# A change to a kernel

A Trainium2 kernel in raw Bass. Each change is traced through the code before it is run; then its result is given, and at the end why.

## The inputs

From the reference program:

~~~python
D_MODEL = 1024
BATCH = 1
SEQ = 256
DEPTH = 1
CHUNK = 64
Q_BLOCK = 128
TOKEN_BLOCK = 128
EPS = 1e-6
SB_HEADS = 8
SB_HEAD_DIM = 64
SB_WIDTH = SB_HEADS * SB_HEAD_DIM
MLA_HEADS = 8
MLA_NOPE_DIM = 64
MLA_ROPE_DIM = 32
MLA_QK_DIM = MLA_NOPE_DIM + MLA_ROPE_DIM
MLA_V_DIM = 64
MLA_Q_RANK = 384
MLA_KV_RANK = 256
MLA_WIDTH = MLA_HEADS * MLA_V_DIM
ROPE_THETA = 10000.0
MIX_WIDTH = SB_WIDTH + MLA_WIDTH
IN_SPLITS = (SB_WIDTH, 2 * SB_WIDTH, 3 * SB_WIDTH,
             3 * SB_WIDTH + MLA_Q_RANK,
             3 * SB_WIDTH + MLA_Q_RANK + MLA_KV_RANK)
IN_PROJ_WIDTH = 3 * SB_WIDTH + MLA_Q_RANK + MLA_KV_RANK + MLA_ROPE_DIM
PEER_HEADS = 8
PEER_N_KEYS = 128
PEER_N_EXPERTS = PEER_N_KEYS * PEER_N_KEYS
PEER_KEY_DIM = 256
PEER_HALF_DIM = PEER_KEY_DIM // 2
PEER_TOPK = 16
DEPTH_2 = 2
GRID_W = 64
CTX_LEN = 256
FOURIER_WIDTH = D_MODEL // 4
FOURIER_GROUPS = 4
FOURIER_GROUP_DIM = FOURIER_WIDTH // FOURIER_GROUPS
DIFF_WIDTH = D_MODEL - FOURIER_WIDTH
def setup_inputs(seed=0):
    out = dict(first_inputs(seed))
    for name, value in second_inputs(seed + 1).items():
        if name != "x":
            out[name + "_2"] = value
    return out
def setup_inputs(seed=0):
    import zlib
    import numpy as np
    out = dict(_drawn_inputs(seed))
    spreads = {}
    factors = {'cq_norm': 5.559,
     'ckv_norm': 3.715,
     'q_norm': 4.879,
     'k_norm': 4.94,
     'sb_out_norm': 4.996,
     'mla_out_norm': 5.003,
     'ffn_norm': 8.0,
     'peer_w_q': 4.932,
     'peer_sub_keys': 4.917,
     'peer_u': 5.431,
     'peer_v': 4.919,
     'mix_norm_g_2': 2.792,
     'ev_lambda_q2_2': 8.0,
     'ev_lambda_k2_2': 8.0,
     'ev_subln_g_2': 25.98,
     'od_pw1_b_2': 43.292,
     'od_dw_b_2': 34.499,
     'od_ln_g_2': 91.336,
     'od_ln_b_2': 200.0,
     'od_pw2_b_2': 156.907,
     'ada_b_2': 3.474,
     'ffn_norm_g_2': 8.0,
     'ev_lambda_q1_2': 6.025,
     'ev_lambda_k1_2': 3.77}
    for name, (base, spread) in spreads.items():
        noise = np.random.default_rng([zlib.crc32(name.encode()), seed]).standard_normal(out[name].shape)
        drawn = base * np.exp(spread * noise) if base else spread * noise
        out[name] = __import__('jax').numpy.asarray(drawn.astype(out[name].dtype))
    for name, factor in factors.items():
        out[name] = (out[name] * factor).astype(out[name].dtype)
    return out
~~~

## The kernel

This version passes the check below. Parts that the changes do not touch are left out, as marked.

~~~python
from contextlib import ExitStack
import numpy as np
import concourse.bass as bass
from concourse import mybir
ALU = mybir.AluOpType
ACT = mybir.ActivationFunctionType
F32 = mybir.dt.float32
F32R = mybir.dt.float32r
I32 = mybir.dt.int32
U32 = mybir.dt.uint32
AX = mybir.AxisListType
P = 128
T = 256
# ... lines 14 to 20 left out
ATT = 3 * P
NKEY, TOPK, PH = 128, 16, 8
J = 128
# ... lines 24 to 28 left out
CONV = 31
# ... lines 30 to 37 left out
NB = 4
LAMBDA_INIT = 0.2
FF_PEEL, FF_UNROLL, FF_LOOPS = 3, 4, 4
GB = 4
ROUND = 12582912.0
ADA_U = 32
# ... lines 44 to 53 left out
    for layer in range(2):
# ... lines 55 to 76 left out
def conv_order():
    order = [("pw1", c) for c in range(PE_CONV[0] + 3)]
    for c in PE_CONV[:-1]:
        order += [("rep", c)] + ([("pw1", c + 3)] if c + 3 < KC else [])
        if c > PE_CONV[0]:
            order.append(("conv", c - 1))
    return order + [("rep", PE_CONV[-1]), ("conv", PE_CONV[-2]), ("mean", 0), ("conv", PE_CONV[-1])]
def plan_groups():
    uq, ukv = ([(what, tb, hf) for hf in range(2) for tb in range(TB)] for what in ("uq", "ukv"))
# ... lines 86 to 97 stand in the diff
            g.append(("s", one))
        if i == H1 + 3:
            g.append(("norm", 3))
# ... lines 101 to 105 left out
    g += [("uw", c) for c in range(UT, J)]
# ... lines 107 to 124 left out
TILES = plan_tiles()
GROUPS = plan_groups()
TILE_NO = {name: n for n, name in enumerate(TILES)}
GROUP_NO = {name: n for n, name in enumerate(GROUPS)}
assert len(TILE_NO) == len(TILES) and len(GROUP_NO) == len(GROUPS)
# ... lines 130 to 132 left out
def squares_before(k):
    return sum((n + 1) // 2 for n in NORM_CHUNKS[:k])
BY_POOL = ("in", "pq", "u", "ek", "ev", "eq", "ef", "pw1", "a", "b")
# ... lines 136 to 143 stand in the diff
    return sum(by_pool(t) for t in TILES[:n])
def dve_no(n):
    return split_no(n) - pool_no(n)
# ... lines 147 to 150 left out
LAST_TILE |= {("uw", c): TILE_NO["u", c] for c in range(UT, J)}
# ... lines 152 to 178 left out
def build(nc, d):
    with ExitStack() as ctx:
        def sb(name, shape, dt=F32):
            return ctx.enter_context(nc.sbuf_tensor(name, shape, dt))
        def sem(name):
            return ctx.enter_context(nc.semaphore(name))
# ... lines 185 to 207 left out
        rT = sb("rT", [P, 4, T])
# ... lines 209 to 215 left out
        acc_all = ctx.enter_context(nc.psum_tensor("acc_all", [P, 2048], F32))
        acc = [acc_all[:, 512 * i:512 * (i + 1)] for i in range(4)]
# ... lines 218 to 222 left out
        ident, iota = con("ident"), con("iota")
        ntri, nones, mask = con("ntri"), con("nones"), con("mask")
        def cut(spec, base=0):
# ... lines 226 to 244 left out
        two = {k: a1[k].rearrange("p (b n) -> p b n", b=2) for k in ("az", "sp", "spm", "dd", "la", "pa", "E", "PT")}
# ... lines 246 to 269 left out
        oneA = sq[:, 0:2 * GB * P].rearrange("p (b g n) -> p b g n", b=2, g=GB)
        oneB = sq[:, 1024:1024 + 2 * GB * P].rearrange("p (b g n) -> p b g n", b=2, g=GB)
# ... lines 272 to 311 left out
        high_ready = sem("high_ready")
        low_by_pool, low_by_dve = sem("low_by_pool"), sem("low_by_dve")
        tile_used = sem("tile_used")
# ... lines 315 to 320 stand in the diff
        wo_first = sem("wo_first")
        pair_done = sem("pair_done")
        c_high, c_low = sem("c_high"), sem("c_low")
# ... lines 324 to 357 left out
        rows_by_dve, rows_by_act, rows_by_pool = sem("rows_by_dve"), sem("rows_by_act"), sem("rows_by_pool")
        distances = sem("distances")
        ada_used = sem("ada_used")
# ... lines 361 to 376 left out
        mo_done, mo_moved = sem("mo_done"), sem("mo_moved")
# ... lines 378 to 386 left out
        def used(eng, n, it=None, per=0):
            eng.wait_ge(tile_used, at(it, per, split_no, n + 1))
        def split_high(n, it=None, per=0):
# ... lines 390 to 395 left out
        def split_low(eng, n, it=None, per=0):
            q = split_no(n)
            eng.wait_ge(high_ready, at(it, per, split_no, n) + 1)
            if q >= 2:
                eng.wait_ge(tile_used, at(it, per, split_no, n) - 1)
            mine = low_by_pool if by_pool(TILES[n]) else low_by_dve
            eng.tensor_tensor(wl[:, q % 2, :], ring[:, n % NS, :], wh[:, q % 2, :], ALU.subtract)\
                .then_inc(mine, 1)
        def low_ready(eng, n, it=None, per=0):
# ... lines 405 to 410 left out
        def full(eng, name):
            b = GROUP_NO[name] % NB
            if name in LAST_TILE:
                used(eng, LAST_TILE[name])
            else:
                eng.wait_ge(bank_full[b], bank_fills(name))
            return psr[b]
        def drains(ins, name):
            return ins.then_inc(bank_drained[GROUP_NO[name] % NB], 1)
        def drained(eng, name):
            b, u = use(GROUP_NO[name], NB)
            eng.wait_ge(bank_drained[b], u + 1)
# ... lines 423 to 425 left out
        def up_no(layer, f, it=None):
# ... lines 427 to 433 left out
            def do(self, ins):
                ins.then_inc(self.s, 1)
                self.n += 1
                self.eng.wait_ge(self.s, self.n)
# ... lines 438 to 448 left out
        def _(sp):
# ... lines 450 to 453 left out
            def released(n, it=None, per=0):
                kind, c = TILES[n][0:2]
# ... lines 456 to 486 left out
            def load_ada(m, it=None):
                if m >= 2:
                    sp.wait_ge(ada_used, m - 1 if it is None else it * 2 + (m - 1))
# ... lines 490 to 497 left out
            while n < len(TILES):
                kind = TILES[n][0]
# ... lines 500 to 515 left out
                elif kind == "v" and TILES[n][1] == NS:
                    full(sp, ("g", T // GB - 1))
                    load_ada(ADA_U)
                    load_ada(ADA_U + 1)
                    count = J // NS - 1
                    with sp.Fori(0, count) as it:
                        load_both(n, ADA_U + 2, it)
                    n += NS * count
                elif kind == "a" and TILES[n][2] == FF_PEEL:
                    with sp.Fori(0, FF_LOOPS) as it:
                        for i in range(3 * FF_UNROLL):
                            load(n + i, it, 3 * FF_UNROLL)
                    n += 3 * FF_UNROLL * FF_LOOPS
                else:
                    load(n)
# ... lines 531 to 536 left out
        def _(pe):
            mm = nc.tensor.matmul
            g_at = [0]
            def bank(name):
                assert GROUPS[g_at[0]] == name, (GROUPS[g_at[0]], name)
                b, u = use(g_at[0], NB)
                g_at[0] += 1
                if u:
                    pe.wait_ge(bank_drained[b], u)
                return psr[b]
            def fills(ins, name):
                ins.then_inc(bank_full[GROUP_NO[name] % NB], 1)
# ... lines 549 to 560 left out
            def raw_product(n, out, width, start=True, sums=None, turn=0):
# ... lines 562 to 565 left out
                for k in range(KC):
                    if sums is not None and k % 2 == 0:
                        pe.wait_ge(squares, squares_before(sums) + k // 2 + 1)
                        for c in (k, k + 1):
                            last = mm(ps[:, 0:T], ones, sq[:, c * T:(c + 1) * T], start=(c == 0), stop=(c == KC - 1),
                                      skip_group_check=True)
# ... lines 572 to 579 left out
                for k in range(KC):
                    last = mm(out[:, 0:cols], wl[:, b, k * P:(k + 1) * P], raw_h[:, k, 0:cols], start=False, stop=True,
                              skip_group_check=True)
# ... lines 583 to 594 left out
            def split_product(n, products, starts=(), low_first=False, it=None, per=0, turn=None, weights_move=False,
                              release=True):
                b = split_no(n) % 2
                def one(out, w, a, start=False, stop=False):
# ... lines 599 to 626 left out
            def split_tokens(tiles, width, blocks):
                at_k, starts = 0, range(0)
                for n in tiles:
                    per = SLOT // width
                    if n == tiles[0]:
                        first = {}
# ... lines 633 to 701 left out
            banks = [bank(("in", 4 + tb)) for tb in range(TB)]
# ... lines 703 to 705 left out
            def scores(hd):
                r, c = 64 * (hd % 2), hd // 2
                ps = bank(("z", hd))
# ... lines 709 to 731 stand in the diff
                    log_sums(one)
                if new is not None:
                    if new == 0:
                        pe.wait_ge(qk_ready, 2)
                    ps = bank(("qkT", new))
# ... lines 737 to 741 left out
                if one is not None:
                    ps = bank(("s", one))
                    drained(pe, ("qkT", one))
# ... lines 745 to 747 left out
                if three is not None:
                    if three % 2 == 0 and three:
                        pe.wait_ge(o_moved, three // 2)
                    pe.wait_ge(sb_probs, three + 1)
                    if three == 0:
                        drained(pe, ("in", 4))
                        drained(pe, ("in", 5))
                    outputs(acc[1], lambda tb: sbv[:, tb, 64 * three:64 * three + 64], two["pa"][:, three % 2, :], three)\
                        .then_inc(o_done, 1)
# ... lines 757 to 763 stand in the diff
            def output_half(ps, n, k0):
                w = tile("wo", n).rearrange("p (k n) -> p k n", k=4)
                for m in range(2):
                    for k in range(4):
                        last = mm(ps[:, m * T:(m + 1) * T], w[:, k, m * P:(m + 1) * P], mixed[:, k0 + k, :],
                                  start=(k0 + m + k == 0), stop=(k0 + k == 7), skip_group_check=True)
# ... lines 770 to 830 left out
            for c in range(T // GB):
                ps = bank(("g", c))
                pe.wait_ge(rows_by_dve, c + 1)
# ... lines 834 to 840 left out
            def expert_out(it=None, first=False):
                for j in range(KC):
# ... lines 843 to 846 left out
                    def products(act_part, weights, start=False, stop=False):
                        for tb in range(TB):
                            for half in range(2):
                                last = mm(sums[2 * tb + half][:, :], act_part[:, j, tb * P:(tb + 1) * P],
                                          weights[:, w, half * 512:(half + 1) * 512], start=start, stop=stop,
                                          skip_group_check=True)
# ... lines 853 to 878 left out
            k0 = bank(("k", 0))
# ... lines 880 to 920 left out
            for what, i in diff_order():
                hd, tb = i // 2, i % 2
# ... lines 923 to 944 left out
                else:
                    pe.wait_ge(o2_moved, i + 1)
                    for tb in range(TB):
                        n = 2 * (2 * i + tb)
                        last = mm(acc[3][:, n:n + 2], osq[:, i, tb * P:(tb + 1) * P], ones[:, 0:2], start=True, stop=True,
                                  skip_group_check=True)
# ... lines 951 to 1012 left out
            def packed_conv(c):
# ... lines 1014 to 1016 left out
                for k in range(TAPG):
                    for b in range(4):
                        last = mm(ps[32 * b:32 * b + 32, 0:T], diag[:, n, k, 32 * b:32 * b + 32],
                                  rep[:, n % 2, b, 4 * k:4 * k + T], start=(k == 0), stop=(k == TAPG - 1),
                                  skip_group_check=True)
# ... lines 1022 to 1053 left out
        def _(act):
            st = Steps(act, act_step)
            A = nc.scalar.activation
            def norm(k, src, n, waits, prev=None, piece_ready=None, gain=None, shift=None, first=None, first_at=0, second_at=2):
# ... lines 1058 to 1062 left out
                if shift is not None:
                    A(raw_h[:, :, T:T + 1], shift.unsqueeze(2), ACT.Copy).then_inc(shift_high, 1)
# ... lines 1065 to 1086 left out
            def rootof(k):
                if k >= BY_LOGS:
# ... lines 1089 to 1093 left out
                    else:
                        drains(log, ("norm", k))
# ... lines 1096 to 1118 left out
            def silu_and_lambda():
# ... lines 1120 to 1122 left out
                drains(A(small[:, 2:4], ps[:, 0:2], ACT.Exp), ("lam",))
# ... lines 1124 to 1139 left out
            def latent_ready(what):
                for hf in range(2):
                    for tb in range(TB):
# ... lines 1143 to 1150 left out
                        drains(ins, (what, tb, hf))
# ... lines 1152 to 1155 left out
            for c in IN_ORDER:
# ... lines 1157 to 1178 left out
                drains(ins, ("in", c))
# ... lines 1180 to 1190 left out
                elif c == 0:
                    rootof(2)
                    latent_ready("uq")
                elif c == 1:
                    latent_ready("ukv")
# ... lines 1196 to 1208 stand in the diff
                        if n == 0:
# ... lines 1210 to 1220 stand in the diff
                    if new >= 2:
                        act.wait_ge(fails, new - 1)
                    az = two["az"][:, b, :]
# ... lines 1224 to 1229 stand in the diff
                if three is not None and three % 2:
                    act.wait_ge(o_done, three + 1)
                    A(sbT[:, three // 2, :], acc[1][:, 0:T], ACT.Copy).then_inc(o_moved, 1)
                if three == H1 - 1:
                    act.wait_ge(o_moved, H1 // 2)
                    norm(3, sbT[:, :, :], 4, [], prev=("norm", 2))
                if four is not None and four % 2:
                    act.wait_ge(mo_done, four + 1)
                    A(mlaT[:, four // 2, :], acc[3][:, 0:T], ACT.Copy).then_inc(mo_moved, 1)
# ... lines 1239 to 1252 left out
            for c in range(2, 8):
                highs_after(("pq", 2 * c), ("pq", 2 * c + 1))
                ps = full(act, ("pq", c))
                drains(A(qT[:, 2 * c:2 * c + 2, :], ps[:, :], ACT.Copy), ("pq", c))
            split_high(TILE_NO["u", 0])
            split_high(TILE_NO["u", 1])
            for tb in range(TB):
                for q in range(4):
                    ps = full(act, ("ss", tb, q))
                    drains(A(sc[:, tb, 4 * q:4 * q + 4, :], ps[:, :].rearrange("p (m n) -> p m n", n=NKEY), ACT.Copy),
                           ("ss", tb, q))
            g0, t0 = GROUP_NO["u", 0], TILE_NO["u", 0]
            def activate(it):
                for i in range(NB):
# ... lines 1267 to 1271 left out
                    A(arena[:, bass.ds(it * (NB * 512) + i * 512, 512)], psr[b][:, :], ACT.Gelu).then_inc(bank_drained[b], 1)
            def gelu_pair(c, it=None):
                for n in (c, c + 1):
                    b, ub = use(GROUP_NO["uw", n], NB)
# ... lines 1276 to 1282 stand in the diff
                    if it is not None or is_split(n + 2):
                        split_high(n + 2, it, NB)
                    used(act, n, it, NB)
# ... lines 1286 to 1291 stand in the diff
                    activate(it)
                act.wait_ge(router_max, tb + 1)
                A(r_b[:, :, :], r_b[:, :, :], ACT.Exp).then_inc(router_exp, 1)
            for n in range(2):
                ps = full(act, ("rt", n))
                A(rT[:, 3, n * P:(n + 1) * P], ps[:, 2 * P:3 * P], ACT.Copy, scale=-1.0)
                drains(A(rT[:, 0:3, n * P:(n + 1) * P], ps[:, 0:3 * P].rearrange("p (q t) -> p q t", q=3), ACT.Copy),
                       ("rt", n))
            nc.scalar.preload_act_table_set("gelu_and_others")
# ... lines 1301 to 1308 stand in the diff
                    full(act, ("g", g_no - 2))
                mine = (0, GB - 1) if g_no % 2 else (GB - 1,)
                for g in mine:
                    ins = A(oneA[:, g_no % 2, g, :], iota, ACT.Abs, scale=-1.0, bias=rT[:, 0, t + g:t + g + 1])
                ins.then_inc(distances, 1)
                act.wait_ge(distances, g_no + 1)
                for g in mine:
                    row = oneA[:, g_no % 2, g, :]
                    ins = A(row, row, ACT.Relu, scale=rT[:, 3, t + g:t + g + 1], bias=rT[:, 2, t + g:t + g + 1])
                ins.then_inc(rows_by_act, 1)
# ... lines 1319 to 1325 stand in the diff
                a = j * T if it is None else it * (KC * T) + j * T
                part = arena[:, a:a + T] if it is None else arena[:, bass.ds(a, T)]
                A(hh[:, j % KC, :], part, ACT.Copy).then_inc(c_high, 1)
            for i in range(NB):
                drained(act, ("g", T // GB - 1 - i))
# ... lines 1331 to 1342 left out
            for half in range(2):
                drains(A(vtok[:, half, :], full(act, ("vs", half))[:, :], ACT.Copy), ("vs", half))
# ... lines 1345 to 1356 left out
            for c in range(1, 3):
                if c == 2:
                    highs_after(("eq", 2 * c), ("eq", 2 * c + 1))
                    ps = full(act, ("q", c))
                    drains(A(qf[:, 2 * c:2 * c + 2, :], ps[:, :].rearrange("p (h t) -> p h t", h=2), ACT.Copy), ("q", c))
# ... lines 1362 to 1365 left out
            drains(A(fT[:, :, :], ps[:, :].rearrange("p (h t) -> p h t", h=2), ACT.Copy), ("f", 0))
            rootof(7)
            for tb in range(TB):
                ps = full(act, ("fy", tb))
                drains(A(Y[:, tb, :], ps[:, :], ACT.Copy), ("fy", tb))
# ... lines 1371 to 1373 left out
            drains(A(kall[:, 0:2, T:S2], ps[:, :].rearrange("p (h t) -> p h t", h=2), ACT.Copy), ("k", 0))
            ps = full(act, ("fz", 0))
            drains(A(ZT[:, :, :], ps[:, :].rearrange("p (h t) -> p h t", h=2), ACT.Copy), ("fz", 0))
            for c in range(3):
                highs_after(("ek", 2 * c))
                if c == 0:
                    ps = full(act, ("fw", 0))
                    drains(A(mix2[:, 6:8, :], ps[:, :].rearrange("p (h t) -> p h t", h=2), ACT.Copy), ("fw", 0))
                highs_after(("ek", 2 * c + 1))
                if c:
                    ps = full(act, ("k", c))
                    drains(A(kall[:, 2 * c:2 * c + 2, T:S2], ps[:, :].rearrange("p (h t) -> p h t", h=2), ACT.Copy), ("k", c))
                ps = full(act, ("kc", c))
                drains(A(kall[:, 2 * c:2 * c + 2, 0:T], ps[:, :].rearrange("p (h t) -> p h t", h=2), ACT.Copy), ("kc", c))
            highs_after(("ev", 0), ("ev", 1))
            for what, s in (("v2", 2), ("vc", 0)):
                ps = full(act, (what, "B"))
                drains(A(vall[:, s:s + 2, 512:768], ps[:, :].rearrange("p (b n) -> p b n", b=2), ACT.Copy), (what, "B"))
            highs_after(("ev", 2), ("ev", 3))
            used(act, TILE_NO["ev", 5])
            for s in range(4):
                A(vall[:, s, 0:512], acc[s][:, :], ACT.Copy).then_inc(values_in, 1)
            for what, i in diff_order():
                if what == "s2":
                    b = i % 2
                    act.wait_ge(neg_max2, i + 1)
                    for c in range(2):
# ... lines 1401 to 1404 left out
                        drains(A(E01[c][i % 3], ps[:, :], ACT.Exp, scale=SBD ** -0.5,
                                 bias=sm(b, 2 + c), accum_out=sm(b, 4 + c)), ("s2", i, c))
                elif what == "aT":
# ... lines 1408 to 1410 left out
                    A(aT[i // 2 % 2][:, :, (i % 2) * P:(i % 2 + 1) * P],
                      acc[i % 2][:, :].rearrange("p (s t) -> p s t", s=4), ACT.Copy).then_inc(aT_moved, 1)
                elif what == "o2":
                    act.wait_ge(o2_made, i + 1)
                    A(osq[:, i, :], acc[2][:, 0:T], ACT.Square)
                    A(oT[:, i, :], acc[2][:, 0:T], ACT.Copy).then_inc(o2_moved, 1)
            act.wait_ge(o_summed, H2)
            inverse_root(small[:, 20:32], small[:, 8:20], acc[3][:, 0:4 * H2:2], VD).then_inc(o_root, 1)
# ... lines 1419 to 1494 left out
            def replicas(c):
# ... lines 1496 to 1498 left out
                for b in range(4):
                    act.wait_ge(rep_made, 4 * n + b + 1)
                    A(rep[:, n % 2, b, :], acc[b][:, 0:REPW], ACT.Copy).then_inc(rep_moved, 1)
# ... lines 1502 to 1524 left out
        def _(dve):
            V = nc.vector
            st = Steps(dve, dve_step)
            TT, TS, STT = V.tensor_tensor, V.tensor_scalar, V.scalar_tensor_tensor
            def norm(k, n=D, out=None):
# ... lines 1530 to 1533 left out
                if k in IN_BANK:
                    TS(ms[:, :], ps[:, 0:T], 1.0 / n, EPS, ALU.mult, ALU.add).then_inc(mean_made, 1)
                    dve.wait_ge(root, k + 1)
                    V.reciprocal(rinv[:, :], rms[:, :]).then_inc(inverted, 1)
                    dve.wait_ge(inverted, IN_BANK.index(k) + 1)
                    return
                drains(TS(ms[:, :], ps[:, 0:T], 1.0 / n, EPS, ALU.mult, ALU.add), ("norm", k))
# ... lines 1541 to 1547 left out
            def normalise(turn, gain, shift=None, between={}, inverse=None, k=None):
                def piece(q):
# ... lines 1550 to 1553 left out
                    for c in (2 * q, 2 * q + 1):
                        ins = STT(out=h[:, c, :], in0=x[:, c, :], scalar=gain[:, c:c + 1], in1=source,
                                  op0=ALU.mult, op1=ALU.mult)
                        if c == 7 and k is not None:
                            drains(ins, ("norm", k))
# ... lines 1559 to 1617 left out
            V.memset(eps, EPS).then_inc(ones_made, 1)
            V.memset(ones, 1.0).then_inc(ones_made, 1)
# ... lines 1620 to 1656 left out
            for n, (src, gname) in enumerate(((qt, "q_norm"), (kt, "k_norm"))):
# ... lines 1658 to 1669 left out
                TS(hm, hm, 1.0 / QKD, EPS, ALU.mult, ALU.add).then_inc(head_ms, 1)
# ... lines 1671 to 1681 left out
                TT(x2, rm[:, 2, :, :, :], rm[:, 3, :, :, :], ALU.add).then_inc(qk_ready, 1)
            for i, new, one, two_, three, four in attention_rounds():
                if two_ is not None:
                    dve.wait_ge(weights_in, two_ + 1)
                    if two_ >= 2:
                        dve.wait_ge(o_done, two_ - 1)
                    TT(two["pa"][:, two_ % 2, :], two["dd"][:, two_ % 2, :], mask, ALU.mult).then_inc(sb_probs, 1)
                    b = two_ % 2
                    drained(dve, ("s", two_))
                    st.do(V.reciprocal(stat[:, b, 6:8], stat[:, b, 4:6]))
                    e = two["E"][:, b, :]
# ... lines 1693 to 1701 stand in the diff
                    ps = full(dve, ("z", new))
                    sp_ = two["sp"][:, b, :]
                    st.do(STT(out=sp_, in0=ps[:, 0:ATT], scalar=0.0, in1=two["az"][:, b, :],
                              op0=ALU.max, op1=ALU.add))
                    TT(two["spm"][:, b, :], sp_, mask, ALU.mult).then_inc(fails, 1)
                    drains(TT(two["dd"][:, b, :], ps[:, 0:ATT], sp_, ALU.subtract), ("z", new))
                if one is not None:
                    b = one % 2
# ... lines 1710 to 1713 left out
                    TS(stat[:, b, 2:4], stat[:, b, 0:2], -QKD ** -0.5, None, ALU.mult).then_inc(neg_max, 1)
# ... lines 1715 to 1718 left out
            for c in range(4):
                ps = full(dve, ("wo", c))
                xs = x[:, 2 * c:2 * c + 2, :]
                drains(TT(xs, ps[:, :].rearrange("p (c t) -> p c t", c=2), xs, ALU.add), ("wo", c))
# ... lines 1723 to 1731 left out
            for c in range(2):
                ps = full(dve, ("pq", c))
                drains(TT(qT[:, 2 * c:2 * c + 2, :], ps[:, :].rearrange("p (c t) -> p c t", c=2),
# ... lines 1735 to 1755 left out
            for tb in range(TB):
# ... lines 1757 to 1760 left out
                first = acc[1][:, 128:256].rearrange("p (h k) -> p h k", h=PH)
# ... lines 1762 to 1782 left out
                TT(r_out[:, tb, 2, :].rearrange("p (h k) -> p h k", h=PH), r_b[:, :, :],
                   small[:, 48:56].unsqueeze(2).broadcast_to([P, PH, TOPK]), ALU.mult).then_inc(routed, 1)
            def modulation(m):
# ... lines 1786 to 1790 left out
                STT(out=w, in0=w, scalar=1.0, in1=c_rows[0], op0=ALU.mult, op1=ALU.mult,
                    accum_out=ada[:, m, 0:1]).then_inc(ada_used, 1)
            def biases():
                dve.wait_ge(ada_used, NADA)
                ada_b = par("ada_b")
                st.do(TT(ada[:, 0:2 * KC, 1], ada[:, 0:2 * KC, 1], ada_b[:, 0:2 * KC], ALU.add))
                TT(ada[:, :, 0], ada[:, :, 0], ada_b, ALU.add).then_inc(ada_ready, 1)
            def gains():
                dve.wait_ge(ada_ready, 1)
                mg, fgn = par("mix_norm_g"), par("ffn_norm_g")
                for n, (layer, part, col, g) in enumerate(((0, 1, 1, mg), (0, 1, 0, mg), (0, 4, 0, fgn),
                                                           (1, 1, 0, mg), (1, 4, 0, fgn))):
                    st.do(STT(out=gsc[:, n, :], in0=mod(layer, part, col), scalar=1.0,
                              in1=g[:, 8 * layer:8 * layer + 8], op0=ALU.add, op1=ALU.mult))
            other = arena[:, J * T - D:J * T]
# ... lines 1806 to 1834 stand in the diff
                for i in range(NB):
                    onto(it, i)
                    rows_of(it * (NB * GB) + (i + 2) * GB, i % 2)
            for i in range(NB):
                onto(n_it - 1, i)
                if i < 2:
                    rows_of(T - 2 * GB + i * GB, i)
# ... lines 1842 to 1862 left out
            for half in range(2):
                drains(V.tensor_copy(vtok[:, 2 + half, :], full(dve, ("vs", 2 + half))[:, :]), ("vs", 2 + half))
            shift_low(1, mod(0, 0))
            for q in range(4):
                ps = full(dve, ("vt", q))
                xs = x[:, 2 * q:2 * q + 2, :]
                drains(TT(xs, ps[:, :].rearrange("p (c t) -> p c t", c=2), xs, ALU.add), ("vt", q))
# ... lines 1870 to 1904 left out
            for i in range(2 * H2 + 1):
                if i < 2 * H2:
# ... lines 1907 to 1911 left out
                    TS(stat[:, b, 2:4], stat[:, b, 0:2], -SBD ** -0.5, None, ALU.mult).then_inc(neg_max2, 1)
# ... lines 1913 to 1924 left out
            for p_ in range(3):
                part = slice(4 * p_, 4 * p_ + 4)
                TT(roots[:, part, :], ident.unsqueeze(1).broadcast_to([P, 4, P]),
                   small[:, 20 + 4 * p_:24 + 4 * p_].unsqueeze(2).broadcast_to([P, 4, P]), ALU.mult).then_inc(o_spread, 1)
            for p_ in range(3):
                piece = slice(p_ * 512, (p_ + 1) * 512)
                ps = full(dve, ("rt2", p_))
                drains(STT(out=a3["mix2"][:, piece], in0=a3["oT"][:, piece], scalar=subln, in1=ps[:, :],
                           op0=ALU.mult, op1=ALU.mult), ("rt2", p_))
            shift_low(2, mod(0, 3))
            for c in range(4):
# ... lines 1936 to 1940 left out
                drains(ins, ("eo", c))
# ... lines 1942 to 1947 left out
            def ffn(layer):
                per = 3 * FF_UNROLL
                def rescale_a(f):
# ... lines 1951 to 1953 left out
                    drains(TT(fs[:, f, :], psr[b][:, 0:T], rinv[:, :], ALU.mult), ("fa", layer, f))
                def step(f, it=None):
                    ga, gb = GROUP_NO["fa", layer, f], GROUP_NO["fb", layer, f]
                    ba, bb = ga % NB, gb % NB
                    if f > 1:
                        dve.wait_ge(a_right, up_no(layer, f, it))
                        TT(fs[:, f % 2, :], psr[ba][:, 0:T], rights[0], ALU.add).then_inc(bank_drained[ba], 1)
                        split_low(nc.vector, TILE_NO["d", layer, f - 1], it, per)
                    q = NF * layer + f + 1
                    if f < 2 and it is None:
                        def rescale_b():
                            used(dve, TILE_NO["b", layer, f])
                            raw_shift(small[:, 10 + f:11 + f], psr[bb])
                            drains(TT(fg[:, f, :], psr[bb][:, 0:T], rinv[:, :], ALU.mult), ("fb", layer, f))
                        def gate():
                            drained(dve, ("fb", layer, f))
                            dve.wait_ge(silued_raw, 2 * layer + f + 1)
                            STT(out=fg[:, f, :], in0=fg[:, f, :], scalar=small[:, 10 + f:11 + f], in1=fs[:, f, :],
                                op0=ALU.add, op1=ALU.mult).then_inc(gated, 1)
# ... lines 1973 to 1976 left out
                        if f == 0:
                            raw_low_parts(TILE_NO["a", layer, 1])
                            rescale_b()
                            def second():
# ... lines 1981 to 1987 stand in the diff
                            gated_low()
                        return
                    dve.wait_ge(b_right, up_no(layer, f, it))
                    TT(psr[bb][:, T:2 * T], psr[bb][:, 0:T], rights[1], ALU.add).then_inc(b_summed, 1)
# ... lines 1992 to 2025 left out
            def gate(c):
                if c < 2:
# ... lines 2028 to 2031 left out
                    TT(csig[:, c, :], acc[2 * c + 1][:, 0:T], rinv[:, :], ALU.mult).then_inc(rescaled, 1)
# ... lines 2033 to 2040 left out
                drains(STT(out=upad[:, c, PADL:PADL + T], in0=ps[:, 0:T], scalar=pb[:, 2 * c:2 * c + 1],
                           in1=csig[:, c % 2, :], op0=ALU.add, op1=ALU.mult), ("pw1", c))
            chunks = range(PE_CONV[0])
            def convolve(k0, k1):
                n = len(chunks)
                with dve.Fori(k0, k1) as k:
                    for i, c in enumerate(chunks):
                        dve.wait_ge(dve_step, k * n + (st.n + i - k0 * n - n + 1))
                        STT(out=cv[:, c, :], in0=upad[:, c, bass.ds(k, T)], scalar=dw[:, bass.ds(k + c * CONV, 1)],
                            in1=cv[:, c, :], op0=ALU.mult, op1=ALU.add).then_inc(dve_step, 1)
                st.n += (k1 - k0) * n
            for c in chunks:
                gate(c)
            for c in chunks:
                if c < 2:
                    dve.wait_ge(gated_raw, c + 1)
                else:
                    drained(dve, ("pw1", c))
# ... lines 2059 to 2067 stand in the diff
            nc.vector.nop().then_inc(conv_sum, 1)
            ps = full(dve, ("mean", 0))
            for c in range(0, KC, 2):
                STT(out=xc[:, c:c + 2, :], in0=ps[:, 0:T].unsqueeze(1).broadcast_to([P, 2, T]), scalar=-1.0 / D,
                    in1=cv[:, c:c + 2, :], op0=ALU.mult, op1=ALU.add).then_inc(centred, 1)
            dve.wait_ge(centred, 4)
            drains(nc.vector.nop(), ("mean", 0))
# ... lines 2075 to 2079 left out
            for c in range(4):
# ... lines 2081 to 2085 left out
                drains(ins, ("pw2", c))
                drained(dve, ("pw2", c))
                xs = x[:, 2 * c:2 * c + 2, :]
                TT(xs, xs, cv2[:, 2 * c:2 * c + 2, :], ALU.add).then_inc(x_added, 1)
# ... lines 2090 to 2102 left out
        def _(pool):
# ... lines 2104 to 2117 left out
            pool.wait_ge(ada_used, ADA_U)
# ... lines 2119 to 2135 left out
            def diagonal(n):
                for _ in range(min(n, len(pieces))):
                    i, k = pieces.pop(0)
                    nc.gpsimd.tensor_tensor(
                        diag[:, i, k * TAPG // 2:(k + 1) * TAPG // 2, :].rearrange("p k (b n) -> p (k b) n", n=32),
                        con("eye32").unsqueeze(1).broadcast_to([P, half, 32]),
                        dw[:, i, k * half:(k + 1) * half].unsqueeze(2).broadcast_to([P, half, 32]),
                        ALU.mult).then_inc(diagonals, 1)
# ... lines 2144 to 2149 stand in the diff
                    if layer == 0 and it is None:
                        if f == 2:
                            nc.gpsimd.memset(a4["up"], 0.0).then_inc(padded, 1)
# ... lines 2153 to 2255 left out
~~~

## The check

Each version is built for the chip and then run in the instruction-level simulator with its race detector on. The run must end, and the outputs must be finite and agree with the reference within bounds. A version can fail by a data race, a semaphore race, a deadlock, NaN or inf, wrong values, a read of memory that it has not written, or a refusal by the build. The simulator fills memory that was never written with NaN and refuses most reads of bytes that still belong to an earlier tile.

## Change 1, to the kernel above

~~~diff
--- before.py
+++ after.py
@@ -86,12 +86,8 @@
     g = [("norm", 0), ("in", 6), ("lam",), ("in", 7), ("in", 8), ("norm", 1), ("in", 0), ("norm", 2)]
     g += uq + [("in", 1)] + ukv + [("in", 2), ("in", 3), ("in", 4), ("in", 5)]
     for i, new, one, two_, three, four in attention_rounds():
-        if three is not None:
-            g.append(("pT", three))
         if new is not None:
             g.append(("z", new))
-        if one is not None:
-            g.append(("t", one))
         if new is not None:
             g.append(("qkT", new))
         if one is not None:
@@ -136,8 +132,9 @@
 BY_DVE = ("v", "d")
 RAW_TILES = [(kind, c) for kind in ("pq", "eq", "pw1") for c in range(4)]
 RAW_TILES += [(kind, layer, f) for layer in range(2) for f in range(2) for kind in ("a", "b")]
+FIRST_DOWN = [("d", layer, 0) for layer in range(2)]
 def by_pool(t):
-    return t[0] in BY_POOL and t not in RAW_TILES
+    return t[0] in BY_POOL and t not in RAW_TILES or t in FIRST_DOWN
 def split_no(n):
     return sum(t[0] in BY_POOL + BY_DVE for t in TILES[:n])
 def pool_no(n):
@@ -315,6 +312,7 @@
         h_made = sem("h_made")
         h_high, h_low = sem("h_high"), sem("h_low")
         hc_high, hc_low = sem("hc_high"), sem("hc_low")
+        pT_made, pT_moved, t_made, t_added = sem("pT_made"), sem("pT_moved"), sem("t_made"), sem("t_added")
         a_right, b_right = sem("a_right"), sem("b_right")
         b_summed, silu_made = sem("b_summed"), sem("silu_made")
         right_moved, activated = sem("right_moved"), sem("activated")
@@ -709,23 +707,27 @@
                 mm(ps[:, 0:T], sbk[r:r + 64, c, 0:P], sbq[r:r + 64, c, :], start=True, stop=True)
                 fills(mm(ps[:, T:ATT], sbk[r:r + 64, c, P:T], sbq[r:r + 64, c, P:T], start=True, stop=True), ("z", hd))
             def log_sums(hd):
-                ps = bank(("t", hd))
+                ps = acc[2]
+                if hd:
+                    pe.wait_ge(t_added, hd)
                 pe.wait_ge(fails, hd + 1)
                 f = two["spm"][:, hd % 2, :]
                 mm(ps[:, 0:T], ntri, f[:, 0:T], start=True, stop=False, skip_group_check=True)
                 mm(ps[:, P:T], nones, f[:, T:ATT], start=False, stop=False, skip_group_check=True)
-                fills(mm(ps[:, T:ATT], ntri, f[:, T:ATT], start=False, stop=True, skip_group_check=True), ("t", hd))
+                mm(ps[:, T:ATT], ntri, f[:, T:ATT], start=False, stop=True, skip_group_check=True).then_inc(t_made, 1)
             def outputs(out, values, weights, hd):
                 r = 64 * (hd % 2)
                 mm(out[r:r + 64, 0:T], values(0), weights[:, 0:T], start=True, stop=False, skip_group_check=True)
                 return mm(out[r:r + 64, P:T], values(1), weights[:, T:ATT], start=False, stop=True, skip_group_check=True)
             for i, new, one, two_, three, four in attention_rounds():
                 if three is not None:
-                    ps = bank(("pT", three))
+                    ps = acc[0]
+                    if three:
+                        pe.wait_ge(pT_moved, three)
                     pe.wait_ge(probs, three + 1)
                     for n in range(3):
                         last = nc.tensor.transpose(ps[:, n * P:(n + 1) * P], two["E"][:, three % 2, n * P:(n + 1) * P], ident)
-                    fills(last, ("pT", three))
+                    last.then_inc(pT_made, 1)
                 if new is not None:
                     scores(new)
                 if one is not None:
@@ -757,7 +759,7 @@
                 if four is not None:
                     if four % 2 == 0 and four:
                         pe.wait_ge(mo_moved, four // 2)
-                    drained(pe, ("pT", four))
+                    pe.wait_ge(pT_moved, four + 1)
                     outputs(acc[3], lambda tb: vt[:, tb, four, :], two["PT"][:, four % 2, :], four).then_inc(mo_done, 1)
             norm(3, 4)
             norm(4, 4)
@@ -1196,13 +1198,13 @@
             nc.scalar.preload_act_table_set("natural_log_exp_and_others")
             for i, new, one, two_, three, four in attention_rounds():
                 if two_ is not None:
-                    drained(act, ("t", two_))
+                    act.wait_ge(t_added, two_ + 1)
                     A(two["dd"][:, two_ % 2, :], two["la"][:, two_ % 2, :], ACT.Exp).then_inc(weights_in, 1)
                     b = two_ % 2
                     ps = full(act, ("s", two_))
                     act.wait_ge(neg_max, two_ + 1)
                     if two_ >= 2:
-                        full(act, ("pT", two_ - 2))
+                        act.wait_ge(pT_made, two_ - 1)
                     for n, (lo, hi) in enumerate(((0, P), (P, ATT))):
                         ins = A(two["E"][:, b, lo:hi], ps[:, lo:hi], ACT.Exp, scale=QKD ** -0.5,
                                 bias=sm(b, 2 + n), accum_out=sm(b, 4 + n))
@@ -1210,11 +1212,6 @@
                             ins.then_inc(act_step, 1)
                             st.n += 1
                     drains(ins, ("s", two_))
-                if three is not None:
-                    ps = full(act, ("pT", three))
-                    if three >= 2:
-                        act.wait_ge(mo_done, three - 1)
-                    drains(A(two["PT"][:, three % 2, :], ps[:, 0:ATT], ACT.Copy), ("pT", three))
                 if new is not None:
                     b = new % 2
                     ps = full(act, ("z", new))
@@ -1224,6 +1221,11 @@
                     st.do(A(az, ps[:, 0:ATT], ACT.Abs))
                     st.do(A(az, az, ACT.Exp, scale=-1.0))
                     A(az, az, ACT.Ln, bias=1.0).then_inc(log_part, 1)
+                if three is not None:
+                    act.wait_ge(pT_made, three + 1)
+                    if three >= 2:
+                        act.wait_ge(mo_done, three - 1)
+                    A(two["PT"][:, three % 2, :], acc[0][:, 0:ATT], ACT.Copy).then_inc(pT_moved, 1)
                 if new is not None:
                     ps = full(act, ("qkT", new))
                     drains(A(qkT[0:QKD, new, :], ps[0:QKD, :], ACT.Copy), ("qkT", new))
@@ -1276,7 +1278,7 @@
                     act.wait_ge(bank_drained[b], ub + 1 if it is None else it + (ub + 1))
                 part = arena[:, c * T:(c + 2) * T] if it is None else arena[:, bass.ds(it * (NB * T) + c * T, 2 * T)]
                 A(part, part, ACT.Gelu).then_inc(activated, 1)
-            def activate_wide(first, it=None):
+            def activate_wide(first, it=None, rows=None):
                 for i in range(NB):
                     c = first + i
                     n = TILE_NO["u", c]
@@ -1286,6 +1288,8 @@
                     A(rights[i], psr[GROUP_NO["uw", c] % NB][:, T:2 * T], ACT.Copy).then_inc(right_moved, 1)
                     if i % 2 == 0 and c > UT:
                         gelu_pair(c - 2, it)
+                    if rows is not None and i == 2:
+                        rows()
             turns = UT // NB
             for tb, (lo, hi) in enumerate(((0, 3), (3, turns // 2))):
                 with act.Fori(lo, hi) as it:
@@ -1301,8 +1305,6 @@
             activate_wide(UT)
             with act.Fori(0, UT // NB - 2) as it:
                 activate_wide(UT + NB, it)
-            activate_wide(J - NB)
-            gelu_pair(J - 2)
             def weigh(g_no):
                 t = g_no * GB
                 if g_no >= 2:
@@ -1319,7 +1321,9 @@
             drained(act, ("rt", 0))
             drained(act, ("rt", 1))
             act.wait_ge(ada_used, ADA_U)
-            for c in range(T // GB):
+            activate_wide(J - NB, rows=lambda: weigh(0))
+            gelu_pair(J - 2)
+            for c in range(1, T // GB):
                 weigh(c)
             t0 = TILE_NO["v", 0]
             def c_highs(j, it=None):
@@ -1693,9 +1697,9 @@
                     TS(e[:, 0:P], e[:, 0:P], sm(b, 6), None, ALU.mult)
                     TS(e[:, P:ATT], e[:, P:ATT], sm(b, 7), None, ALU.mult).then_inc(probs, 1)
                 if one is not None:
-                    ps = full(dve, ("t", one))
+                    dve.wait_ge(t_made, one + 1)
                     drained(dve, ("z", one))
-                    drains(TT(two["la"][:, one % 2, :], ps[:, 0:ATT], two["dd"][:, one % 2, :], ALU.add), ("t", one))
+                    TT(two["la"][:, one % 2, :], acc[2][:, 0:ATT], two["dd"][:, one % 2, :], ALU.add).then_inc(t_added, 1)
                 if new is not None:
                     b = new % 2
                     dve.wait_ge(log_part, new + 1)
@@ -1806,29 +1810,30 @@
             dve.wait_ge(c_spread, 1)
             drained(dve, ("rt", 0))
             drained(dve, ("rt", 1))
+            keys = acc[2][:, 0:P]
+            def rows_of(t, b):
+                if b == 0:
+                    TS(oneA[:, b, 0, :], keys, rT[:, 0, bass.ds(t, 1)], rT[:, 2, bass.ds(t, 1)], ALU.is_equal, ALU.mult)
+                TT(oneB[:, b, :, :], keys.unsqueeze(1).broadcast_to([P, GB, P]),
+                   rT[:, 1, bass.ds(t, GB)].unsqueeze(2).broadcast_to([P, GB, P]), ALU.is_equal).then_inc(rows_by_dve, 1)
             modulation(0)
             for c in range(UT, J):
+                if c == J - 1:
+                    st.do(V.tensor_copy(keys, iota))
+                    rows_of(0, 0)
+                    rows_of(GB, 1)
                 dve.wait_ge(right_moved, c - UT + 1)
                 drains(TT(arena[:, c * T:(c + 1) * T], psr[GROUP_NO["uw", c] % NB][:, 0:T], rights[c % NB], ALU.add),
                        ("uw", c))
                 if c % 2 == 0 and c < J - 2:
                     modulation((c - UT) // 2 + 1)
             act_out = arena[:, :].rearrange("p (j t) -> p j t", t=T)
-            keys = acc[2][:, 0:P]
-            st.do(V.tensor_copy(keys, iota))
-            def rows_of(t, b):
-                if b == 0:
-                    TS(oneA[:, b, 0, :], keys, rT[:, 0, bass.ds(t, 1)], rT[:, 2, bass.ds(t, 1)], ALU.is_equal, ALU.mult)
-                TT(oneB[:, b, :, :], keys.unsqueeze(1).broadcast_to([P, GB, P]),
-                   rT[:, 1, bass.ds(t, GB)].unsqueeze(2).broadcast_to([P, GB, P]), ALU.is_equal).then_inc(rows_by_dve, 1)
             def onto(it, i):
                 b = (GROUP_NO["g", 0] + i) % NB
                 dve.wait_ge(bank_full[b], it + bank_fills(("g", i)))
                 part = act_out[:, :, bass.ds(it * (NB * GB) + i * GB, GB)]
                 TT(part, psr[b][:, :].rearrange("p (g n) -> p n g", g=GB), part, ALU.mult)\
                     .then_inc(bank_drained[b], 1)
-            rows_of(0, 0)
-            rows_of(GB, 1)
             n_it = T // GB // NB
             dve.wait_ge(activated, UT // 2)
             with dve.Fori(0, n_it - 1) as it:
@@ -1981,7 +1986,7 @@
                                 gated_low()
                                 raw_low_parts(TILE_NO["b", layer, 1])
                             normalise((3, 5)[layer], gsc[:, (2, 4)[layer], :], mod(layer, 3),
-                                      {0: gate, 1: second, 2: lambda: split_low(nc.vector, TILE_NO["d", layer, 0])})
+                                      {0: gate, 1: second})
                         else:
                             rescale_b()
                             gate()
@@ -2059,9 +2064,10 @@
                 TS(cv[:, c, :], upad[:, c, 0:T], dw[:, c * CONV:c * CONV + 1], par("dw_b")[:, c:c + 1],
                    ALU.mult, ALU.add).then_inc(dve_step, 1)
             st.n += len(chunks)
-            taps = (1, 4, 5, 8, 12, 16, CONV)
+            taps = (1, 1, 3, 5, 8, 12, CONV)
             for i, (k0, k1) in enumerate(zip(taps, taps[1:])):
-                convolve(k0, k1)
+                if k1 > k0:
+                    convolve(k0, k1)
                 if i < len(PE_CONV):
                     gate(PE_CONV[i])
             dve.wait_ge(dve_step, st.n)
@@ -2144,6 +2150,8 @@
             def ffn(layer):
                 def step(f, it=None):
                     if f < 2 and it is None:
+                        if f:
+                            split_low(nc.gpsimd, TILE_NO["d", layer, 0])
                         return
                     for what in ("a", "b"):
                         split_low(nc.gpsimd, TILE_NO[what, layer, f], it, 3 * FF_UNROLL)
~~~

### Trace

1. Diff hunks in order.
 - `plan_groups`: the `("pT", three)` and `("t", one)` groups leave the psr rotation; three groups remain per full round (z, qkT, s).
 - `by_pool`: `("d", layer, 0)` moves to Pool through `FIRST_DOWN`.
 - Four new semaphores: `pT_made, pT_moved, t_made, t_added`.
 - PE `log_sums` writes acc[2]; the transposes write acc[0]; `four` waits on `pT_moved`.
 - ACT: waits renamed; the copy of acc[0] into `PT` moves after the `Ln` of `new`.
 - ACT: `activate_wide` gains `rows`; the last call, `activate_wide(J - NB)`, with `gelu_pair(J - 2)`, moves below the waits on rt and `ada_used`; `weigh(0)` runs inside it.
 - DVE: `t` reads acc[2]; `keys`, `rows_of(0, 0)` and `rows_of(GB, 1)` move into the loop at `c == J - 1`.
 - DVE and Pool: the low split of d tile 0 goes from DVE `normalise` to Pool `step(1)`.
 - DVE: `taps` changes, with an empty first interval skipped.

2. Do the new attention counts match? For head 0 PE writes acc[2] and raises `t_made` to 1 on the last matmul. DVE waits `t_made >= one + 1` = 1, adds, and raises `t_added` to 1. For head 1 PE waits `t_added >= 1`. ACT waits `t_added >= two_ + 1` before its Exp of `la` into `dd`. Head 7: PE waits 7, DVE waits 8, ACT waits 8. Each semaphore has a single incrementing engine, so bank reuse and readers are ordered.

3. And the transposes? PE for head 0 waits `probs >= 1`, writes acc[0], and raises `pT_made` on the third. ACT waits `pT_made >= 1`, copies, and raises `pT_moved`. PE for head 1 waits `pT_moved >= 1`; `four = 0` waits `pT_moved >= 1`, and head 7 waits 8. ACT overwriting E for `two_ = 2` waits `pT_made >= 1`, so head 0's transposes have read that slot. PT slot reuse keeps `mo_done >= three - 1`. All of these operands are legal: PE writes PSUM, and ACT and DVE read one PSUM tensor each.

4. Could the moved PT copy lock a round? PE's order is transpose of `three`, then `scores(new)`, and ACT's `z` work for `new` needs PE's scores, not this round's PT. `four` needs the copy only for an earlier `three`. No cycle appears. Who held acc[0] and acc[2] just before head 0 is in left-out lines; at `three == 0` the printed code shows only `drained(pe, ("in", 4))` and `("in", 5)`, which guard PE's read of `sbv`. No fault can be drawn from that.

5. Now the moved `activate_wide`. First the value of UT. The wide calls are `activate_wide(UT)`, then `Fori(0, UT // NB - 2)` from UT + NB, then `activate_wide(J - NB)`. The loop ends at UT + 4 + (UT − 8) = 2·UT − 4. That has to equal J − NB = 124, so UT = 64. The DVE wait `activated >= UT // 2` = 32 agrees with (128 − 64) / 2 = 32 pairs.

6. `right_moved` on ACT: one increment per chunk, from `A(rights[i], ...).then_inc(right_moved, 1)`. The first call gives 4. The loop has 64/4 − 2 = 14 trips and gives 56. So 60 stand before the last call; chunk 124 supplies 61, and 127 supplies 64.

7. `ada_used` on DVE: `modulation(m)` increments it once, at `accum_out=ada[:, m, 0:1]).then_inc(ada_used, 1)`. The load side agrees with one per modulation: `load_ada(m)` waits `m - 1` for a two-slot buffer. `modulation(0)` comes before the loop. In the loop, `if c % 2 == 0 and c < J - 2: modulation((c - UT) // 2 + 1)`. First trip c = 64: wait `right_moved >= 1`, drain, modulation(1), count 2. Middle trip c = 96: wait 33, modulation(17), count 18. Trip c = 122: wait 59, modulation(30), count 31. Trip c = 123: wait 60, no modulation. Trip c = 124: wait `right_moved >= 61`, then modulation(31), count 32. Trips 125 to 127 add none, since 126 is not below 126.

8. Question: what does ACT demand before it supplies the 61st `right_moved`? The new order is `drained(act, ("rt", 0))`, `drained(act, ("rt", 1))`, `act.wait_ge(ada_used, ADA_U)`, then `activate_wide(J - NB, rows=lambda: weigh(0))`. `ADA_U = 32`. The 32nd increment is modulation(31), which stands after `dve.wait_ge(right_moved, c - UT + 1)` with c = 124, that is 61. That 61st increment is ACT's i = 0 copy inside the call ACT has not reached.

9. Can anything break the ring? ACT is halted at `ada_used >= 32` with the count at 31. DVE is halted at `right_moved >= 61` with the count at 60. The Trainium skill's PSUM page describes the ScalarE and VectorE queues as strict FIFO, so neither engine can reach the later instruction first. Pool only waits on `ada_used` (`pool.wait_ge(ada_used, ADA_U)`) in the printed lines, and the only printed increment is in DVE's `modulation`. In the old order ACT made all 64 `right_moved` increments before this wait, so the ring did not exist. It is now closed on every schedule.

10. Remaining places. `rows_of(0, 0)` at c = 127 would use `keys` after `st.do` waits for its copy. DVE reads rT after the two rt drains. `weigh(0)` writes only g = 3 of oneA slot 0, while DVE writes g = 0. These do not overlap.

11. d tile 0: `by_pool` routes `split_low` to `low_by_pool` through the same function that counts `pool_no`, and Pool runs it in `step(1)`, before the f = 2 a tile. Its inputs `ring` and `wl` are SBUF, legal for Pool. Taps: (1, 1) is skipped, then 1–3, 3–5, 5–8, 8–12, 12–31 cover taps 1 to 30 once. `st.n` stays consistent, because no convolve is called for the empty interval.

12. Weighing: the attention edits balance in the printed lines. The deciding fault is the unchanged `act.wait_ge(ada_used, ADA_U)` now ahead of the copy that DVE needs to reach count 32. ACT and DVE would wait on each other for ever, with no dependence on timing. The expected failure is a deadlock in the first layer's expert phase.

Verdict before the run: it deadlocks (chance of passing: 3 in 100).

### Result

The version deadlocked.

~~~text
DeadlockException: Deadlock detected!
simulate(): machine quiescent with 30 timeline(s) still parked — deadlock:
  core 0 I-12375: parked on SemWait { wait: SyncWait { sync_type: semaphore, id: 104, ant_name: Some("high_ready"), wait_mode: sem_ge_reg, wait_value: None, wait_reg: Some("Pool_tmp_12372") }, receive_overhead_ns: 8 }
  core 0 I-2429: parked on SemWait { wait: SyncWait { sync_type: semaphore, id: 104, ant_name: Some("high_ready"), wait_mode: sem_ge_reg, wait_value: None, wait_reg: Some("PE_tmp_2426") }, receive_overhead_ns: 29 }
  core 0 I-296: parked on SemWait { wait: SyncWait { sync_type: semaphore, id: 105, ant_name: Some("low_by_pool"), wait_mode: sem_ge_imm, wait_value: Some(157), wait_reg: None }, receive_overhead_ns: 0 }
  core 0 I-7476: parked on SemWait { wait: SyncWait { sync_type: semaphore, id: 182, ant_name: Some("ada_used"), wait_mode: sem_ge_imm, wait_value: Some(32), wait_reg: None }, receive_overhead_ns: 4 }
[cut]
~~~

## Trying a fix

Steps 8 and 9 found this: the message's `ada_used` wait for 32 is ACT's `ADA_U` wait. The parked `high_ready` waits likely need splits in the unreached `activate_wide(J - NB)`. Only `weigh(0)` needs the count, so the wait belongs in `rows`, behind the copies.

~~~diff
--- before.py
+++ after.py
@@ -1321,6 +1321,8 @@
             drained(act, ("rt", 0))
             drained(act, ("rt", 1))
-            act.wait_ge(ada_used, ADA_U)
-            activate_wide(J - NB, rows=lambda: weigh(0))
+            def first_rows():
+                act.wait_ge(ada_used, ADA_U)
+                weigh(0)
+            activate_wide(J - NB, rows=first_rows)
             gelu_pair(J - 2)
             for c in range(1, T // GB):
~~~

At `i == 2` ACT has made copies 61 to 63 of `right_moved`, so DVE can run `modulation(31)` at chunk 124 and raise `ada_used` to 32 before ACT asks for it. `weigh(0)` keeps its full guard, and `weigh(1)` onwards follow it. No count changes. The remaining risk is a hidden fault: aliases of acc[0] and acc[2], or the place of d tile 0 among the Pool splits, which rest on left-out lines. Chance of passing: 82 in 100.

The patched version failed with a data race.

~~~text
RaceCondition: Single-core race (core 0)
WRITE(ring) without proper synchronization with prior op READ(ring) which is DVE instruction #1311, but this WRITE is only synchronized with DVE instructions through #1310. The current op is SDMA packets on HWDGE queue of SP (qSPDynamicHW) engines 0,1,2,3,4,5,6,7,8,9,10,11,12,13,14,15 (#457 on engine 0).
Prior Instruction I-11483 : DVE TensorTensor wait:S[tile_used]>=R[DVE_tmp_11480] out=[dt.float32r@wl_set:[[2048, 128], [1, 1024]]] in=[dt.float32@ring_set:[[4096, 128], [1, 1024]], dt.float32r@wh_set:[[2048, 128], [1, 1024]]] op=AluOpType.subtract  update:S[low_by_dve]++1
[cut]
~~~

### A second try, on top of the first

The deadlock is gone and another fault that it hid now shows. A ring DMA from SP is not ordered after DVE's `low_by_dve` subtract, which waits on a register and so stands in a loop. The ring has 4096 / 1024 = 4 slots, so in the feed-forward loop the first trip's first load, a tile 3, likely replaces the tile four before it, d tile 0. `FIRST_DOWN` gives that tile to Pool, so the left-out `released` likely picks `low_by_pool` for every trip. From the second trip the slot holds d tile 4, then 8 and 12, split by DVE, and that wait does not cover them. The first trip can be traced apart, so that the looped trips start from d tile 4. This keeps Pool's split of d tile 0, which undoing `FIRST_DOWN` would lose.

~~~diff
--- before.py
+++ after.py
@@ -521,8 +521,11 @@
                     n += NS * count
                 elif kind == "a" and TILES[n][2] == FF_PEEL:
-                    with sp.Fori(0, FF_LOOPS) as it:
+                    for i in range(3 * FF_UNROLL):
+                        load(n + i)
+                    n += 3 * FF_UNROLL
+                    with sp.Fori(0, FF_LOOPS - 1) as it:
                         for i in range(3 * FF_UNROLL):
                             load(n + i, it, 3 * FF_UNROLL)
-                    n += 3 * FF_UNROLL * FF_LOOPS
+                    n += 3 * FF_UNROLL * (FF_LOOPS - 1)
                 else:
                     load(n)
~~~

The twelve loads of the first trip get plain waits, d tile 0's on Pool. The three looped trips start four tiles further in `f`, where the released tile is d tile 4 and belongs to DVE on every trip. The total stays 12 + 36 = 48 loads a layer. The risk is that the left-out `released` or tile order differs from this reading, or that a later fault was hidden. Chance of passing: 84 in 100.

The patched version passed the check.

The second run confirms that the `ada_used` deadlock is gone. The pass confirms that the `ring` race goes once the first trip stands outside the loop; the patched version was not run on a chip. The released tile and its semaphore were inferred, since the lines that settle them are left out, so that account stays likely. "Only `weigh(0)` needs the count" holds inside that call; the later `weigh(c)` calls stand behind the same wait, and which bytes it guards rests on left-out lines. The patch cures both faults and gives up only some loop compactness.

## Why change 1 failed

A wait may not stand ahead of increments that the awaited engine needs to meet it. Before the change ACT made all 64 `right_moved` increments first, which kept the two engines apart.

A chip would hang too: both waits are in the program, and the Trainium skill's PSUM page calls the ScalarE and VectorE queues strict FIFO.

The second fault has its own rule. A looped wait is traced once, so its semaphore is chosen once; only its count moves with the trip. The split of every tile that one traced wait stands for must therefore be covered by that one semaphore, unless another wait covers it. Before the change DVE split every d tile, so a choice made from d tile 0 suited the later trips. `FIRST_DOWN` ended that. The new load of the slot was then not ordered after the increment of DVE's later split, nor after that split's read. That `released` chooses in this way is likely, since its body is left out.

The trace in hindsight. Steps 5 to 9 decided the first failure, and the numbers recounted there hold: UT is 64, 60 increments precede the last wide call, and `ada_used` stops at 31. Step 4 rested on left-out lines for the earlier holders of acc[0] and acc[2]; the patched version keeps those edits and passed, so in the simulator that doubt closes. Step 11 judged the d tile's move to Pool by its split and its counts. It did not look at SP's loop, which likely also waits for those splits before it reuses a slot, and the race that the second run found lay there. It also misnamed the operands: the inputs of the split are `ring` and `wh`, and `wl` is its output; all three are in SBUF, so the legality that it judged stands.

To carry over. When a block that raises a semaphore is moved below a wait, count how many increments the waited-for engine still needs from that block before it can meet the wait. When one tile's work moves to another engine, check each looped wait that stands for that tile on any of its trips.
